# A change to a kernel

A Trainium2 kernel in Tile for eight cores. Each change is traced through the code before it is run; then its result is given, and at the end why.

## The inputs

From the reference program:

~~~python
D_MODEL = 1024
BATCH = 1
SEQ = 256
DEPTH = 2
D_MIX = D_MODEL
D_POOL = D_MIX // 2
D_HGRN = D_MIX - D_POOL
POOL_WINDOWS = (2, 4, 8, 16)
N_POOL_GROUPS = len(POOL_WINDOWS)
POOL_GROUP_DIM = D_POOL // N_POOL_GROUPS
HGRN_HEADS = 4
HGRN_HEAD_DIM = D_HGRN // HGRN_HEADS
CHUNK = 64
D_IN = D_POOL + 4 * D_HGRN
D_FF = ((8 * D_MODEL // 3 + 127) // 128) * 128
ALPHA = (2.0 * DEPTH) ** 0.25
BETA = (8.0 * DEPTH) ** -0.25
LN_EPS = 1e-5
RMS_EPS = 1e-6
kernel_name = "macaron_pool_hgrn2_deepnorm_hybrid"
_drawn_inputs = setup_float32
def setup_float32(seed: int = 0) -> dict:
    key = jax.random.key(0)
    ks = jax.random.split(key, 16)
    nrm = jax.random.normal
    f32 = jnp.float32
    x = nrm(ks[0], (BATCH, SEQ, D_MODEL), f32)
    w_in = nrm(ks[1], (DEPTH, D_MODEL, D_IN), f32) * D_MODEL ** -0.5
    pool_w = nrm(ks[2], (DEPTH, N_POOL_GROUPS, POOL_GROUP_DIM, POOL_GROUP_DIM), f32) * POOL_GROUP_DIM ** -0.5
    pool_scale = 1.0 + 0.02 * nrm(ks[3], (DEPTH, D_POOL), f32)
    lb_param = 0.5 * nrm(ks[4], (DEPTH, D_HGRN), f32)
    hgrn_norm_g = 1.0 + 0.02 * nrm(ks[5], (DEPTH, HGRN_HEAD_DIM), f32)
    w_out = nrm(ks[6], (DEPTH, D_MIX, D_MODEL), f32) * (D_MIX ** -0.5 * BETA)
    ffn1_gate = nrm(ks[7], (DEPTH, D_MODEL, D_FF), f32) * D_MODEL ** -0.5
    ffn1_up = nrm(ks[8], (DEPTH, D_MODEL, D_FF), f32) * D_MODEL ** -0.5
    ffn1_down = nrm(ks[9], (DEPTH, D_FF, D_MODEL), f32) * (D_FF ** -0.5 * BETA)
    ffn2_gate = nrm(ks[10], (DEPTH, D_MODEL, D_FF), f32) * D_MODEL ** -0.5
    ffn2_up = nrm(ks[11], (DEPTH, D_MODEL, D_FF), f32) * D_MODEL ** -0.5
    ffn2_down = nrm(ks[12], (DEPTH, D_FF, D_MODEL), f32) * (D_FF ** -0.5 * BETA)
    ln_g = 1.0 + 0.02 * nrm(ks[13], (DEPTH, 3, D_MODEL), f32)
    ln_b = 0.02 * nrm(ks[14], (DEPTH, 3, D_MODEL), f32)
    return {"x": x, "w_in": w_in, "pool_w": pool_w, "pool_scale": pool_scale, "lb_param": lb_param,
            "hgrn_norm_g": hgrn_norm_g, "w_out": w_out, "ffn1_gate": ffn1_gate, "ffn1_up": ffn1_up,
            "ffn1_down": ffn1_down, "ffn2_gate": ffn2_gate, "ffn2_up": ffn2_up, "ffn2_down": ffn2_down,
            "ln_g": ln_g, "ln_b": ln_b}
def setup_float32(seed=0):
    import zlib
    import numpy as np
    out = dict(_drawn_inputs(seed))
    spreads = {}
    factors = {'pool_scale': 8.0, 'hgrn_norm_g': 8.0}
    for name, (base, spread) in spreads.items():
        noise = np.random.default_rng([zlib.crc32(name.encode()), seed]).standard_normal(out[name].shape)
        drawn = base * np.exp(spread * noise) if base else spread * noise
        out[name] = __import__('jax').numpy.asarray(drawn.astype(out[name].dtype))
    for name, factor in factors.items():
        out[name] = (out[name] * factor).astype(out[name].dtype)
    return out
def setup_inputs():
    return {k: jnp.asarray(v).astype(jnp.bfloat16) for k, v in setup_float32(0).items()}
~~~

## The kernel

This version passes the check below.

~~~python
import ml_dtypes
import numpy as np
from concourse import mybir
import concourse.bass as bass
AF = mybir.ActivationFunctionType
ALU = mybir.AluOpType
BF = mybir.dt.bfloat16
F32 = mybir.dt.float32
I32 = mybir.dt.int32
ET = mybir.EngineType
GROUPS = [list(range(8))]
ALPHA = 4.0 ** 0.25
ALPHA_HI = float(np.float32(ALPHA).astype(ml_dtypes.bfloat16))
ALPHA_LO = ALPHA - ALPHA_HI
LN_EPS = 1e-5
RMS_EPS = 1e-6
FCH = [(0, 128), (128, 128), (256, 96)]
NLEV = 6
def input_shard_spec():
    ax = ("core_a", "core_b", "hbm")
    col = (None, None, ax)
    row = (None, ax, None)
    return {
        "ffn1_gate": col, "ffn1_up": col, "ffn1_down": row,
        "ffn2_gate": col, "ffn2_up": col, "ffn2_down": row,
    }
def _const_table():
    eye = np.eye(128, dtype=np.float32)
    s = np.arange(128)
    a = s[:, None] % 32
    b = np.arange(32)[None, :]
    masks = [(a == b)]
    for l in range(1, NLEV):
        m = 2 ** (l - 1)
        masks.append(((a // m) % 2 == 0) & (b // m == a // m + 1))
    msk = np.stack(masks, 1).astype(np.float32).reshape(128, NLEV * 32)
    blk = (s[:, None] // 32 == np.arange(128)[None, :] // 32).astype(np.float32)
    return np.concatenate(
        [eye, 0.5 * eye, ALPHA_HI * eye, ALPHA_LO * eye,
         np.ones((128, 128), np.float32), msk, blk], 1).astype(ml_dtypes.bfloat16)
def _stat_table():
    b = np.kron(np.eye(16), np.ones((8, 8))) / 1024
    eps = np.zeros((128, 2))
    eps[:, 1] = LN_EPS
    return np.concatenate([b, eps], 1).astype(np.float32)
def _pool_table():
    out = np.zeros((4, 128, 3, 128), np.float32)
    for g, w in enumerate((2, 4, 8, 16)):
        m = np.zeros((256, 256), np.float32)
        for t in range(256):
            lo = max(0, t - w + 1)
            m[lo:t + 1, t] = 1.0 / min(t + 1, w)
            m[t, t] -= 1.0
        out[g, :, 0] = m[:128, :128]
        out[g, :, 1] = m[128:, 128:]
        out[g, :, 2] = m[:128, 128:]
    return out.reshape(4 * 128, 3 * 128).astype(ml_dtypes.bfloat16)
def kernel(tc, ins, outs):
    nc = tc.nc
    V, A, P, T = nc.vector, nc.scalar, nc.gpsimd, nc.tensor
    pid = nc.partition_id()
    head = pid // 2
    other = pid + 1 - (pid % 2) * 2
    stab = nc.inline_tensor(_stat_table(), name="stab")
    ctab = nc.inline_tensor(_const_table(), name="ctab")
    ptab = nc.inline_tensor(_pool_table(), name="ptab")
    import contextlib
    st = contextlib.ExitStack()
    with st:
        sb = st.enter_context(tc.sbuf_pool(name="sb", bufs=1))
        wk = st.enter_context(tc.sbuf_pool(name="wk", bufs=1))
        ps = st.enter_context(tc.psum_pool(name="ps", bufs=2))
        ps1 = st.enter_context(tc.psum_pool(name="ps1", bufs=1))
        NC = 128 * 5 + NLEV * 32 + 128
        cst = sb.tile([128, NC], BF, name="cst")
        eye, half_eye = cst[:, 0:128], cst[:, 128:256]
        alpha_hi, alpha_lo = cst[:, 256:384], cst[:, 384:512]
        ones1 = cst[:, 512:640]
        msk = cst[:, 640:640 + NLEV * 32]
        blk = cst[:, 640 + NLEV * 32:NC]
        stt = sb.tile([128, 130], F32, name="stt")
        sumb, epsc = stt[:, 0:128], stt[:, 128:130]
        zero = sb.tile([128, 512], BF, name="zero")
        V.memset(zero[:], 0.0)
        pm = sb.tile([128, 3, 128], BF, name="pm")
        vec = sb.tile([128, 128], BF, name="vec")
        xin = sb.tile([128, 2, 1024], BF, name="xin")
        xv = ins["x"][0].rearrange("(h t) d -> t h d", h=2)
        dummy = sb.tile([128, 8], BF, name="dummy")
        A.activation(dummy[:], zero[:, 0:8], AF.Silu)
        nc.scalar.dma_start(out=cst[:, 0:128], in_=ctab[:, 0:128])
        nc.sync.dma_start(out=xin[:, 0, :], in_=xv[:, 0, :])
        V.memset(vec[:], 0.0)
        W, loads = {}, []
        def ld(cost, out, in_):
            loads.append((cost, out, in_))
        def load_ffn(l, f):
            wg = sb.tile([128, 8, 352], BF, name=f"wg{l}{f}")
            wu = sb.tile([128, 8, 352], BF, name=f"wu{l}{f}")
            wd = sb.tile([128, 3, 1024], BF, name=f"wd{l}{f}")
            g = ins[f"ffn{f}_gate"][l].rearrange("(k p) f -> p k f", p=128)
            u = ins[f"ffn{f}_up"][l].rearrange("(k p) f -> p k f", p=128)
            for k in (0, 4):
                ld(1.1, wg[:, k:k + 4, :], g[:, k:k + 4, :])
            if (l, f) == (0, 1):
                ld(0.8, xin[:, 1, :], xv[:, 1, :])
            for k in (0, 4):
                ld(1.1, wu[:, k:k + 4, :], u[:, k:k + 4, :])
            d = ins[f"ffn{f}_down"][l]
            for k in range(2):
                ld(0.8, wd[:, k, :], d[128 * k:128 * k + 128, :])
            ld(0.6, wd[0:96, 2, :], d[256:352, :])
            W[l, f] = (wg, wu, wd)
        def load_mix(l):
            w = ins["w_in"][l].rearrange("(k p) f -> p k f", p=128)
            wf = sb.tile([128, 8, 128], BF, name=f"wf{l}")
            wq = sb.tile([128, 8, 128], BF, name=f"wq{l}")
            wsg = sb.tile([128, 8, 64], BF, name=f"wsg{l}")
            wvu = sb.tile([128, 8, 256], BF, name=f"wvu{l}")
            wo = sb.tile([128, 1024], BF, name=f"wo{l}")
            pw = sb.tile([128, 64], BF, name=f"pw{l}")
            ld(1.45, wf[:], w[:, :, bass.ds(head * 128 + 1024, 128)])
            ld(1.45, wq[:], w[:, :, bass.ds(head * 128 + 512, 128)])
            ld(0.73, wvu[:, :, 0:64], w[:, :, bass.ds(pid * 64 + 1536, 64)])
            ld(0.73, wvu[:, :, 64:128], w[:, :, bass.ds(other * 64 + 1536, 64)])
            ld(1.45, wvu[:, :, 128:256], w[:, :, bass.ds(head * 128, 128)])
            ld(0.73, wsg[:], w[:, :, bass.ds(pid * 64 + 2048, 64)])
            pwv = ins["pool_w"][l].rearrange("g c d -> (g c) d")
            ld(0.1, pw[:], pwv[bass.ds(head * 128, 128), bass.ds((pid % 2) * 64, 64)])
            if l == 0:
                ld(0.3, pm[:], ptab[:, :].rearrange("(g s) (k t) -> g s k t", g=4, k=3)[bass.ds(head, 1)].squeeze(0))
            ld(0.38, wo[0:64, :], ins["w_out"][l][bass.ds(pid * 64 + 512, 64), :])
            ld(0.38, wo[64:128, :], ins["w_out"][l][bass.ds(pid * 64, 64), :])
            W[l, "m"] = (wf, wq, wsg, wvu, wo, pw)
        def issue(us, dep=None):
            while loads and us > 0:
                cost, out, in_ = loads.pop(0)
                i = nc.sync.dma_start(out=out, in_=in_)
                if dep is not None:
                    tc.add_manual_dep(i.ins, dep.ins.name, mybir.DependencyInfo(
                        mybir.DependencyClass.Sync, mybir.DependencyReason.DATA), reason="pace")
                us -= cost
        load_ffn(0, 1)
        issue(100)
        nc.scalar.dma_start(out=cst[:, 128:NC], in_=ctab[:, 128:NC])
        nc.scalar.dma_start(out=stt[:], in_=stab[:, :])
        nc.scalar.dma_start(out=vec[0:48, :], in_=ins["ln_g"].rearrange("l i (q f) -> (l i q) f", q=8))
        nc.scalar.dma_start(out=vec[48:96, :], in_=ins["ln_b"].rearrange("l i (q f) -> (l i q) f", q=8))
        nc.scalar.dma_start(out=vec[96:98, :], in_=ins["lb_param"][:, bass.ds(head * 128, 128)])
        nc.scalar.dma_start(out=vec[98:100, 0:64], in_=ins["hgrn_norm_g"][:, bass.ds((pid % 2) * 64, 64)])
        nc.scalar.dma_start(out=vec[98:100, 64:128], in_=ins["pool_scale"][:, bass.ds(pid * 64, 64)])
        load_mix(0)
        issue(1.4)
        load_ffn(0, 2)
        load_ffn(1, 1)
        load_mix(1)
        load_ffn(1, 2)
        vecT = sb.tile([128, 128], F32, name="vecT")
        lbt = sb.tile([128, 2], F32, name="lbt")
        lbc = sb.tile([128, 2], F32, name="lbc")
        gtab = {}
        def setup_vec():
            p = ps1.tile([128, 512], F32, tag="z", name="vps")
            T.matmul(p[:, 0:128], vec[:], eye, start=True, stop=True)
            A.copy(vecT[:], p[:, 0:128])
            V.tensor_tensor(lbt[:, 0:1], vecT[:, 97:98], vecT[:, 96:97], op=ALU.subtract)
            A.activation(lbt[:, 1:2], lbt[:, 0:1], AF.Tanh, scale=0.5)
            V.tensor_scalar(lbc[:, 0:1], lbt[:, 1:2], -0.25, 0.25, op0=ALU.mult, op1=ALU.add)
            V.tensor_scalar(lbc[:, 1:2], lbt[:, 1:2], 0.25, 0.75, op0=ALU.mult, op1=ALU.add)
        def setup_tab(cols):
            p = ps1.tile([128, 512], F32, tag="z", name="vps")
            for j, col in enumerate(cols):
                sel = sb.tile([128, 128], BF, name=f"sel{col}")
                P.tensor_copy(sel[:].rearrange("p (t q) -> p t q", q=8), erep(col))
                T.matmul(p[:, 128 * j:128 * j + 128], sel[:], vec[:], start=True, stop=True)
            t = sb.tile([128, len(cols), 128], BF, name=f"gtab{cols[0]}")
            A.copy(t[:].rearrange("p a b -> p (a b)"), p[:, 0:128 * len(cols)])
            for j, col in enumerate(cols):
                gtab[col] = t[:, j, :]
        def erep(col):
            return eye[:, col:col + 8].unsqueeze(1).broadcast_to([128, 16, 8])
        wm = {}
        for h in range(2):
            for i in range(8):
                n = max(64 >> i, 1)
                t = sb.tile([128, n, 4], F32, name=f"wm{h}_{i}")
                V.memset(t[:], 1.0)
                wm[h, i] = t
        sbig = {}
        for h in range(2):
            t = sb.tile([128, 128], BF, name=f"sbig{h}")
            P.memset(t[:], 0.0)
            sbig[h] = t
        xT, xown = {}, {}
        def load_x(h):
            xT[h] = sb.tile([128, 128, 8], BF, name=f"xT0{h}")
            for q4 in range(2):
                p = ps1.tile([128, 512], F32, tag=("z", "mx")[q4], name="xps")
                for j in range(4):
                    q = q4 * 4 + j
                    T.matmul(p[:, j * 128:(j + 1) * 128], xin[:, h, q * 128:(q + 1) * 128], eye, start=True, stop=True)
                for j in range(2):
                    q = q4 * 4 + j * 2
                    dst = xT[h][:, :, q:q + 2].rearrange("p t q -> p q t")
                    src = p[:, j * 256:(j + 1) * 256].rearrange("p (q t) -> p q t", q=2)
                    if q4:
                        V.tensor_copy(dst, src)
                    else:
                        A.copy(dst, src)
            xown[h] = sb.tile([128, 128], BF, name=f"xo0{h}")
            P.tensor_copy(xown[h][:], xT[h][:].rearrange("p t q -> p (t q)")[:, bass.ds(pid * 128, 128)])
        def filler(n):
            p = ps1.tile([128, 512], F32, tag="mx", name="fill")
            for _ in range(n):
                T.matmul(p[:], zero[:, 0:128], zero[:], start=True, stop=True)
        sent = {}
        def send(cc, k, l, i, h, part):
            recv = bufs["rv", l, i, h]
            inc = cc.remote_dma_broadcast_einops(recv[:], part[:], remote_sem=cc.sems[2 * k],
                                                 rearrange="R (S t) (q f) -> S (t q) R f", sizes=dict(S=8, q=8))
            cc.wait_inc(cc.sems[2 * k], inc, acquire=[recv[:]])
        def x1(l, i, h, ident):
            recv = bufs["rv", l, i, h]
            z = ps1.tile([128, 512], F32, tag="z", name="z")
            T.matmul(z[:, 0:128], xown[h][:], alpha_hi, start=True, stop=False)
            T.matmul(z[:, 0:128], xown[h][:], alpha_lo, start=False, stop=False)
            for r in range(8):
                T.matmul(z[:, 0:128], ident, recv[:, r, :], start=False, stop=(r == 7))
            st = wk.tile([128, 2], F32, tag=f"st{h}", name="st")
            jk = wk.tile([128, 128], BF, tag=f"jk{h}", name="jk")
            A.activation(jk[:], z[:, 0:128], AF.Copy, accum_out=st[:, 0:1])
            A.activation(jk[:], z[:, 0:128], AF.Square, accum_out=st[:, 1:2])
            sent[h] = (z, st)
        def x2a(l, i, h):
            z, st = sent[h]
            T.matmul(z[:, 128:130], sumb, st[:], start=True, stop=True)
            mb = wk.tile([128, 2], F32, tag=f"mb{h}", name="mb")
            v = wk.tile([128, 1], F32, tag=f"var{h}", name="var")
            rstd = wk.tile([128, 1], F32, tag=f"rs{h}", name="lnr")
            z3 = wk.tile([128, 128], F32, tag=f"z3{h}", name="z3")
            V.tensor_tensor(mb[:], z[:, 128:130], epsc, op=ALU.add)
            V.scalar_tensor_tensor(v[:], mb[:, 0:1], mb[:, 0:1], mb[:, 1:2], op0=ALU.mult, op1=ALU.subtract, reverse1=True)
            P.tensor_tensor(rstd[:], v[:], mhalf[:], op=ALU.pow)
            col = (l * 3 + i) * 8
            V.scalar_tensor_tensor(z3[:], z[:, 0:128], mb[:, 0:1], gtab[col], op0=ALU.subtract, op1=ALU.mult)
            sent[h] = (z, z3, rstd)
        def x2b(cc, k, l, i, h):
            ag = cc.sems[2 * k + 1]
            s, z3, rstd = sent[h]
            col = 48 + (l * 3 + i) * 8
            xo = sb.tile([128, 128], BF, name=f"xo{l}{i}{h}")
            if l == 1 and i == 2:
                last_op = V.scalar_tensor_tensor(xo[:], z3[:], rstd[:], gtab[col], op0=ALU.mult, op1=ALU.add)
                nat = bufs["ag", l, i, h]
                inc = cc.remote_dma_broadcast_einops(nat[:], xo[:], remote_sem=ag, repeat="R (t q) f -> S (R t) (q f)", sizes=dict(q=8))
                cc.wait_inc(ag, inc, acquire=[nat[:]])
                nc.sync.dma_start(out=outs[0][0, 128 * h:128 * h + 128, :], in_=nat[:])
            else:
                zn = wk.tile([128, 128], BF, tag=f"zn{h}", name="zn")
                V.tensor_scalar(zn[:], z3[:], rstd[:], None, op0=ALU.mult)
                T.matmul(s[:, 256:384], vec[:], erep(col), start=True, stop=False)
                T.matmul(s[:, 256:384], zn[:], eye, start=False, stop=True)
                last_op = V.tensor_copy(xo[:], s[:, 256:384])
                xt = bufs["ag", l, i, h]
                inc = cc.remote_dma_broadcast_einops(xt[:].rearrange("p (r t) q -> p r (t q)", r=8), xo[:], remote_sem=ag,
                                                     repeat="R p f -> S p R f")
                cc.wait_inc(ag, inc, acquire=[xt[:]])
                xT[h], xown[h] = xt, xo
            issue(1.8, last_op)
        def evac(part, c, dn):
            o = part[:, c * 256:(c + 1) * 256]
            return V.tensor_copy(o, dn[:, 0:256]) if c % 2 == 0 else A.copy(o, dn[:, 0:256])
        def ffn(cc, k, l, f, h):
            wg, wu, wd = W[l, f]
            i = 0 if f == 1 else 2
            hT = wk.tile([128, 3, 128], BF, tag=f"hT{h}", name="hT")
            x = xT[h]
            gus = [None] * 3
            def mm(j, a, ks):
                o, n = FCH[j]
                for q in ks:
                    T.matmul(gus[j][0:n, a, :], (wg, wu)[a][:, q, o:o + n], x[:, :, q], start=(q == 0), stop=(q == 7))
            def act(j):
                n = FCH[j][1]
                sg = wk.tile([128, 128], BF, tag=f"sg{h}{j}", name="sg")
                A.activation(sg[0:n, :], gus[j][0:n, 0, :], AF.Silu)
                V.tensor_tensor(hT[0:n, j, :], gus[j][0:n, 1, :], sg[0:n, :], op=ALU.mult)
            first = (l, f) == (0, 1)
            for j in range(3):
                if first and h:
                    gus[j] = ps.tile([128, 2, 128], F32, tag="dn", name="gu", bufs=3)
                else:
                    gus[j] = ps.tile([128, 2, 128], F32, tag="gu", name="gu", bufs=3)
                if not first:
                    mm(j, 0, range(4))
                    yield
                    mm(j, 0, range(4, 8))
                    yield
                    mm(j, 1, range(4))
                    yield
                    mm(j, 1, range(4, 8))
                    act(j)
                    yield
            if first:
                for a in range(2):
                    for ks in (range(0, 4), range(4, 8)):
                        for j in range(3):
                            mm(j, a, ks)
                    yield
                for j in range(3):
                    act(j)
            part = wk.tile([128, 1024], BF, tag=f"part{h}", name="part")
            dns = {}
            def down(c, js):
                if c not in dns:
                    dns[c] = ps.tile([128, 512], F32, tag="dn", name="dn", bufs=3)
                for j in js:
                    n = FCH[j][1]
                    T.matmul(dns[c][:, 0:256], hT[0:n, j, :], wd[0:n, j, c * 256:(c + 1) * 256], start=(j == 0), stop=(j == 2))
                return evac(part, c, dns[c]) if 2 in js else None
            down(0, (0, 1))
            down(1, (0, 1))
            down(0, (2,))
            down(1, (2,))
            if not first:
                yield
            down(2, (0, 1, 2))
            e = down(3, (0, 1, 2))
            send(cc, k, l, i, h, part)
            issue(1.8, e)
            yield
            x1(l, i, h, half_eye)
            yield
            x2a(l, i, h)
            yield
            x2b(cc, k, l, i, h)
            yield
        carry = {}
        def mixer(cc, k, l, h):
            wf, wq, wsg, wvu, wo, pw = W[l, "m"]
            x = xT[h]
            QA = wk.tile([128, 9, 128], BF, tag=f"QA{h}", name="QA")
            KB = wk.tile([128, 9, 128], BF, tag=f"KB{h}", name="KB")
            fp = ps.tile([128, 2, 128], F32, tag="gu", name="fp", bufs=3)
            for q in range(8):
                T.matmul(fp[:, 0, :], wf[:, q, :], x[:, :, q], start=(q == 0), stop=(q == 7))
            for q in range(8):
                T.matmul(fp[:, 1, :], wq[:, q, :], x[:, :, q], start=(q == 0), stop=(q == 7))
            th = wk.tile([128, 128], F32, tag=f"th{h}", name="th")
            A.activation(th[:], fp[:, 0, :], AF.Tanh, scale=0.5)
            fg = wm[h, 0][:, :, 1:3]
            th3 = th[:].rearrange("p (n e) -> p n e", e=2)
            kb3 = KB[:, 0, :]
            if l == 0:
                V.tensor_scalar(fg, th3, 0.5, 0.5, op0=ALU.mult, op1=ALU.add)
                V.tensor_scalar(kb3, th[:], -0.5, 0.5, op0=ALU.mult, op1=ALU.add)
            else:
                kf = wk.tile([128, 128], F32, tag=f"kf{h}", name="kf")
                V.tensor_scalar(fg, th3, lbc[:, 0:1], lbc[:, 1:2], op0=ALU.mult, op1=ALU.add)
                V.tensor_scalar(kf[:], th[:], -1.0, 1.0, op0=ALU.mult, op1=ALU.add)
                V.tensor_tensor(kb3, kf[:], lbc[:, 0:1].to_broadcast([128, 128]), op=ALU.mult)
            A.activation(QA[:, 0, :], fp[:, 1, :], AF.Copy, scale=128.0 ** -0.5)
            V.tensor_tensor(QA[:, 1, :].rearrange("p (n e) -> p n e", e=2), QA[:, 0, :].rearrange("p (n e) -> p n e", e=2), fg, op=ALU.mult)
            P.tensor_copy(KB[:, 1, :], KB[:, 0, :])
            yield
            vp = ps.tile([128, 512], F32, tag="dn", name="vp", bufs=3)
            for q in range(8):
                T.matmul(vp[:, 0:256], x[:, :, q], wvu[:, q, :], start=(q == 0), stop=(q == 7))
            gp = ps.tile([128, 2, 128], F32, tag="gu", name="gp", bufs=3)
            for q in range(8):
                T.matmul(gp[0:64, 0, :], wsg[:, q, :], x[:, :, q], start=(q == 0), stop=(q == 7))
            vu = wk.tile([128, 256], BF, tag=f"vu{h}", name="vu")
            A.copy(vu[:], vp[:, 0:256])
            sg = wk.tile([128, 128], BF, tag=f"sgm{h}", name="sgm")
            A.activation(sg[0:64, :], gp[0:64, 0, :], AF.Silu)
            pp = ps.tile([128, 2, 128], F32, tag="gu", name="pp", bufs=3)
            T.matmul(pp[:, 0, :], vu[:, 128:256], pm[:, h, :], start=True, stop=(h == 0))
            if h == 1:
                T.matmul(pp[:, 0, :], carry["vu"][:, 128:256], pm[:, 2, :], start=False, stop=True)
            pt = wk.tile([128, 128], BF, tag=f"pt{h}", name="pt")
            A.copy(pt[:], pp[:, 0, :])
            T.matmul(pp[64:128, 1, :], pw[:], pt[:], start=True, stop=True)
            yT = wk.tile([128, 128], BF, tag=f"yT{h}", name="yT")
            A.activation(yT[64:128, :], pp[64:128, 1, :], AF.Copy, scale=vecT[64:128, 98 + l:99 + l])
            yield
            for i in range(7):
                m = 1 << i
                w = wm[h, i]
                n = 64 >> i
                if i < 6:
                    wn = wm[h, i + 1]
                    V.tensor_tensor(wn[:, :, 1:3], w[:, :, 1].rearrange("p (n e) -> p n e", e=2),
                                    w[:, :, 2].rearrange("p (n e) -> p n e", e=2), op=ALU.mult)
                lv = i + 1
                sh = [128, n, 2, m]
                def v4(tile, lev):
                    return tile[:, lev, :].rearrange("p (n e m) -> p n e m", e=2, m=m)
                V.tensor_tensor(v4(QA, lv + 1), v4(QA, lv), w[:, :, 0:2].unsqueeze(3).broadcast_to(sh), op=ALU.mult)
                P.tensor_tensor(v4(KB, lv + 1), v4(KB, lv), w[:, :, 2:4].unsqueeze(3).broadcast_to(sh), op=ALU.mult)
            yield
            sp = ps1.tile([128, NLEV, 32], F32, tag="mx", name="sp")
            for lv in range(NLEV):
                for b in range(4):
                    c = slice(32 * b, 32 * b + 32)
                    T.matmul(sp[c, lv, :], KB[:, lv, c], QA[:, lv, c], start=True, stop=True)
            sm = wk.tile([128, NLEV, 32], BF, tag=f"sm{h}", name="sm")
            V.tensor_tensor(sm[:].rearrange("p l t -> p (l t)"), sp[:].rearrange("p l t -> p (l t)"), msk, op=ALU.mult)
            sd = wk.tile([128, 32], F32, tag=f"sd{h}", name="sd")
            V.tensor_reduce(sd[:], sm[:].rearrange("p l t -> p t l"), axis=mybir.AxisListType.X, op=ALU.add)
            sx = wk.tile([128, 128], BF, tag=f"sx{h}", name="sx")
            V.tensor_tensor(sx[:].rearrange("p (a t) -> p a t", a=4), sd[:].unsqueeze(1).broadcast_to([128, 4, 32]),
                            blk.rearrange("p (a t) -> p a t", a=4), op=ALU.mult)
            bp = ps.tile([128, 2, 128], F32, tag="dn", name="bp", bufs=3)
            T.matmul(bp[0:32, 0, 32:64], KB[:, 6, 0:32], QA[:, 6, 32:64], start=True, stop=True)
            T.matmul(bp[64:96, 0, 96:128], KB[:, 6, 64:96], QA[:, 6, 96:128], start=True, stop=True)
            T.matmul(bp[0:64, 0, 64:128], KB[:, 7, 0:64], QA[:, 7, 64:128], start=True, stop=True)
            A.copy(sbig[h][0:32, 32:64], bp[0:32, 0, 32:64])
            A.copy(sbig[h][64:96, 96:128], bp[64:96, 0, 96:128])
            A.copy(sbig[h][0:64, 64:128], bp[0:64, 0, 64:128])
            if h == 1:
                T.matmul(bp[:, 1, :], carry["k"], QA[:, 8, :], start=True, stop=True)
                sc = wk.tile([128, 128], BF, tag="sc", name="sc")
                A.copy(sc[:], bp[:, 1, :])
            yield
            op = ps.tile([128, 2, 128], F32, tag="gu", name="op", bufs=3)
            T.matmul(op[:, 0, :], vu[:, 0:128], sx[:], start=True, stop=False)
            T.matmul(op[:, 0, :], vu[:, 0:128], sbig[h][:], start=False, stop=(h == 0))
            if h == 1:
                T.matmul(op[:, 0, :], carry["vu"][:, 0:128], sc[:], start=False, stop=True)
            if h == 0:
                carry["k"], carry["vu"] = KB[:, 8, :], vu
            o2 = wk.tile([128, 128], BF, tag=f"o2{h}", name="o2")
            A.activation(o2[:], op[:, 0, :], AF.Square)
            og = wk.tile([128, 128], BF, tag=f"og{h}", name="og")
            V.scalar_tensor_tensor(og[0:64, :], op[0:64, 0, :], vecT[0:64, 98 + l:99 + l], sg[0:64, :], op0=ALU.mult, op1=ALU.mult)
            rs = ps1.tile([128, 512], F32, tag="mx", name="rs")
            T.matmul(rs[:, 0:1], o2[:], ones1[:, 0:1], start=True, stop=True)
            yield
            rv = wk.tile([128, 1], F32, tag=f"rvv{h}", name="rvv")
            V.tensor_scalar(rv[:], rs[:, 0:1], 1.0 / 128, RMS_EPS, op0=ALU.mult, op1=ALU.add)
            rstd = wk.tile([128, 1], F32, tag=f"rstd{h}", name="rstd")
            P.tensor_tensor(rstd[:], rv[:], mhalf[:], op=ALU.pow)
            dg = wk.tile([128, 128], BF, tag=f"dg{h}", name="dg")
            V.tensor_tensor(dg[:], eye, rstd[:].to_broadcast([128, 128]), op=ALU.mult)
            T.matmul(rs[0:64, 128:256], ones1[:, 0:64], dg[:], start=True, stop=True)
            V.tensor_tensor(yT[0:64, :], og[0:64, :], rs[0:64, 128:256], op=ALU.mult)
            part = wk.tile([128, 1024], BF, tag=f"part{h}", name="part")
            for c in range(4):
                dn = ps.tile([128, 512], F32, tag="dn", name="dn", bufs=3)
                T.matmul(dn[:, 0:256], yT[:], wo[:, c * 256:(c + 1) * 256], start=True, stop=True)
                e = evac(part, c, dn)
            send(cc, k, l, 1, h, part)
            issue(1.8, e)
            yield
            x1(l, 1, h, eye)
            yield
            x2a(l, 1, h)
            yield
            x2b(cc, k, l, 1, h)
            yield
        bufs = {}
        for l in range(2):
            for i in range(3):
                for h in range(2):
                    bufs["rv", l, i, h] = sb.tile([128, 8, 128], BF, name=f"rv{l}{i}{h}")
                    if (l, i) == (1, 2):
                        bufs["ag", l, i, h] = sb.tile([128, 1024], BF, name=f"nat{h}")
                    else:
                        bufs["ag", l, i, h] = sb.tile([128, 128, 8], BF, name=f"xT{l}{i}{h}")
        mhalf = sb.tile([128, 1], F32, name="mhalf")
        V.memset(mhalf[:], -0.5)
        with tc.collective(replica_groups=GROUPS, sems=24, shared_outs=[b[:] for b in bufs.values()]) as cc, \
                tc.manual_schedule(engines={ET.PE}):
            def go(g, n=1):
                for _ in range(n):
                    next(g)
            def tail(new, old):
                go(new, 9); go(old)
                go(new, 3); go(old)
                go(new); go(old)
                go(new)
            filler(7)
            load_x(0)
            fa, fb = ffn(cc, 0, 0, 1, 0), ffn(cc, 1, 0, 1, 1)
            go(fa)
            load_x(1)
            go(fb)
            go(fa)
            setup_vec()
            setup_tab((0, 8, 16))
            setup_tab((24, 32, 40, 88))
            go(fb)
            go(fa)
            go(fb)
            go(fa, 3)
            for l in range(2):
                if l == 1:
                    fb = ffn(cc, 7, l, 1, 1)
                    tail(fb, fa)
                ma = mixer(cc, 6 * l + 2, l, 0)
                mb = mixer(cc, 6 * l + 3, l, 1)
                go(ma, 2); go(fb)
                go(ma); go(fb, 2)
                go(ma, 2)
                go(mb, 1); go(ma)
                go(mb, 1); go(ma)
                go(mb, 1); go(ma, 2)
                go(mb, 3)
                fa = ffn(cc, 6 * l + 4, l, 2, 0)
                tail(fa, mb)
                fb = ffn(cc, 6 * l + 5, l, 2, 1)
                tail(fb, fa)
                if l == 0:
                    fa = ffn(cc, 6, 1, 1, 0)
                    tail(fa, fb)
                else:
                    go(fb, 3)
~~~

## The check

Each version is built for the chip and then run in the instruction-level simulator with its race detector on. The run must end, and the outputs must be finite and agree with the reference within bounds. A version can fail by a data race, a semaphore race, a deadlock, NaN or inf, wrong values, a read of memory that it has not written, or a refusal by the build. The simulator fills memory that was never written with NaN and refuses most reads of bytes that still belong to an earlier tile. Tile gives a tile its slot at its first write; tiles of one tag take their slots in the order in which the code first writes them, while other ready work may be reordered; a deadlock over slots is found when the kernel is built.

## Change 1, to the kernel above

~~~diff
--- before.py
+++ after.py
@@ -16,6 +16,7 @@
 RMS_EPS = 1e-6
 FCH = [(0, 128), (128, 128), (256, 96)]
 NLEV = 6
+AG_LOADS = {(0, 0, 0): 3.3, (0, 0, 1): 3.0, (0, 1, 0): 3.2, (1, 0, 1): 2.2, (1, 1, 0): 3.2}
 def input_shard_spec():
     ax = ("core_a", "core_b", "hbm")
     col = (None, None, ax)
@@ -34,10 +35,9 @@
         m = 2 ** (l - 1)
         masks.append(((a // m) % 2 == 0) & (b // m == a // m + 1))
     msk = np.stack(masks, 1).astype(np.float32).reshape(128, NLEV * 32)
-    blk = (s[:, None] // 32 == np.arange(128)[None, :] // 32).astype(np.float32)
     return np.concatenate(
         [eye, 0.5 * eye, ALPHA_HI * eye, ALPHA_LO * eye,
-         np.ones((128, 128), np.float32), msk, blk], 1).astype(ml_dtypes.bfloat16)
+         np.ones((128, 128), np.float32), msk], 1).astype(ml_dtypes.bfloat16)
 def _stat_table():
     b = np.kron(np.eye(16), np.ones((8, 8))) / 1024
     eps = np.zeros((128, 2))
@@ -71,13 +71,12 @@
         wk = st.enter_context(tc.sbuf_pool(name="wk", bufs=1))
         ps = st.enter_context(tc.psum_pool(name="ps", bufs=2))
         ps1 = st.enter_context(tc.psum_pool(name="ps1", bufs=1))
-        NC = 128 * 5 + NLEV * 32 + 128
+        NC = 128 * 5 + NLEV * 32
         cst = sb.tile([128, NC], BF, name="cst")
         eye, half_eye = cst[:, 0:128], cst[:, 128:256]
         alpha_hi, alpha_lo = cst[:, 256:384], cst[:, 384:512]
         ones1 = cst[:, 512:640]
-        msk = cst[:, 640:640 + NLEV * 32]
-        blk = cst[:, 640 + NLEV * 32:NC]
+        msk = cst[:, 640:NC]
         stt = sb.tile([128, 130], F32, name="stt")
         sumb, epsc = stt[:, 0:128], stt[:, 128:130]
         zero = sb.tile([128, 512], BF, name="zero")
@@ -142,13 +141,14 @@
                 us -= cost
         load_ffn(0, 1)
         issue(100)
-        nc.scalar.dma_start(out=cst[:, 128:NC], in_=ctab[:, 128:NC])
-        nc.scalar.dma_start(out=stt[:], in_=stab[:, :])
-        nc.scalar.dma_start(out=vec[0:48, :], in_=ins["ln_g"].rearrange("l i (q f) -> (l i q) f", q=8))
-        nc.scalar.dma_start(out=vec[48:96, :], in_=ins["ln_b"].rearrange("l i (q f) -> (l i q) f", q=8))
-        nc.scalar.dma_start(out=vec[96:98, :], in_=ins["lb_param"][:, bass.ds(head * 128, 128)])
-        nc.scalar.dma_start(out=vec[98:100, 0:64], in_=ins["hgrn_norm_g"][:, bass.ds((pid % 2) * 64, 64)])
-        nc.scalar.dma_start(out=vec[98:100, 64:128], in_=ins["pool_scale"][:, bass.ds(pid * 64, 64)])
+        def late_consts():
+            nc.scalar.dma_start(out=cst[:, 128:NC], in_=ctab[:, 128:NC])
+            nc.scalar.dma_start(out=stt[:], in_=stab[:, :])
+            nc.scalar.dma_start(out=vec[0:48, :], in_=ins["ln_g"].rearrange("l i (q f) -> (l i q) f", q=8))
+            nc.scalar.dma_start(out=vec[48:96, :], in_=ins["ln_b"].rearrange("l i (q f) -> (l i q) f", q=8))
+            nc.scalar.dma_start(out=vec[96:98, :], in_=ins["lb_param"][:, bass.ds(head * 128, 128)])
+            nc.scalar.dma_start(out=vec[98:100, 0:64], in_=ins["hgrn_norm_g"][:, bass.ds((pid % 2) * 64, 64)])
+            nc.scalar.dma_start(out=vec[98:100, 64:128], in_=ins["pool_scale"][:, bass.ds(pid * 64, 64)])
         load_mix(0)
         issue(1.4)
         load_ffn(0, 2)
@@ -266,7 +266,7 @@
                                                      repeat="R p f -> S p R f")
                 cc.wait_inc(ag, inc, acquire=[xt[:]])
                 xT[h], xown[h] = xt, xo
-            issue(1.8, last_op)
+            issue(AG_LOADS.get((l, i, h), 0), last_op)
         def evac(part, c, dn):
             o = part[:, c * 256:(c + 1) * 256]
             return V.tensor_copy(o, dn[:, 0:256]) if c % 2 == 0 else A.copy(o, dn[:, 0:256])
@@ -327,7 +327,7 @@
             down(2, (0, 1, 2))
             e = down(3, (0, 1, 2))
             send(cc, k, l, i, h, part)
-            issue(1.8, e)
+            issue(1.4 if first else 3.4, e)
             yield
             x1(l, i, h, half_eye)
             yield
@@ -340,7 +340,7 @@
             wf, wq, wsg, wvu, wo, pw = W[l, "m"]
             x = xT[h]
             QA = wk.tile([128, 9, 128], BF, tag=f"QA{h}", name="QA")
-            KB = wk.tile([128, 9, 128], BF, tag=f"KB{h}", name="KB")
+            KB = wk.tile([128, 8, 128], BF, tag=f"KB{h}", name="KB")
             fp = ps.tile([128, 2, 128], F32, tag="gu", name="fp", bufs=3)
             for q in range(8):
                 T.matmul(fp[:, 0, :], wf[:, q, :], x[:, :, q], start=(q == 0), stop=(q == 7))
@@ -361,18 +361,34 @@
                 V.tensor_tensor(kb3, kf[:], lbc[:, 0:1].to_broadcast([128, 128]), op=ALU.mult)
             A.activation(QA[:, 0, :], fp[:, 1, :], AF.Copy, scale=128.0 ** -0.5)
             V.tensor_tensor(QA[:, 1, :].rearrange("p (n e) -> p n e", e=2), QA[:, 0, :].rearrange("p (n e) -> p n e", e=2), fg, op=ALU.mult)
-            P.tensor_copy(KB[:, 1, :], KB[:, 0, :])
+            for i in range(7):
+                m = 1 << i
+                w = wm[h, i]
+                n = 64 >> i
+                if i < 6:
+                    wn = wm[h, i + 1]
+                    V.tensor_tensor(wn[:, :, 1:3], w[:, :, 1].rearrange("p (n e) -> p n e", e=2),
+                                    w[:, :, 2].rearrange("p (n e) -> p n e", e=2), op=ALU.mult)
+                sh = [128, n, 2, m]
+                def v4(tile, lev):
+                    return tile[:, lev, :].rearrange("p (n e m) -> p n e m", e=2, m=m)
+                if i < 6 or h == 1:
+                    V.tensor_tensor(v4(QA, i + 2), v4(QA, i + 1), w[:, :, 0:2].unsqueeze(3).broadcast_to(sh), op=ALU.mult)
+                if i < 6 or h == 0:
+                    P.tensor_tensor(v4(KB, i + 1), v4(KB, i), w[:, :, 2:4].unsqueeze(3).broadcast_to(sh), op=ALU.mult)
+            yield
+            gp = ps.tile([128, 2, 128], F32, tag="gu", name="gp", bufs=3)
+            for q in range(8):
+                T.matmul(gp[0:64, 0, :], wsg[:, q, :], x[:, :, q], start=(q == 0), stop=(q == 7))
+            sg = wk.tile([128, 128], BF, tag=f"sgm{h}", name="sgm")
+            A.activation(sg[0:64, :], gp[0:64, 0, :], AF.Silu)
             yield
             vp = ps.tile([128, 512], F32, tag="dn", name="vp", bufs=3)
             for q in range(8):
                 T.matmul(vp[:, 0:256], x[:, :, q], wvu[:, q, :], start=(q == 0), stop=(q == 7))
-            gp = ps.tile([128, 2, 128], F32, tag="gu", name="gp", bufs=3)
-            for q in range(8):
-                T.matmul(gp[0:64, 0, :], wsg[:, q, :], x[:, :, q], start=(q == 0), stop=(q == 7))
             vu = wk.tile([128, 256], BF, tag=f"vu{h}", name="vu")
             A.copy(vu[:], vp[:, 0:256])
-            sg = wk.tile([128, 128], BF, tag=f"sgm{h}", name="sgm")
-            A.activation(sg[0:64, :], gp[0:64, 0, :], AF.Silu)
+            yield
             pp = ps.tile([128, 2, 128], F32, tag="gu", name="pp", bufs=3)
             T.matmul(pp[:, 0, :], vu[:, 128:256], pm[:, h, :], start=True, stop=(h == 0))
             if h == 1:
@@ -383,37 +399,17 @@
             yT = wk.tile([128, 128], BF, tag=f"yT{h}", name="yT")
             A.activation(yT[64:128, :], pp[64:128, 1, :], AF.Copy, scale=vecT[64:128, 98 + l:99 + l])
             yield
-            for i in range(7):
-                m = 1 << i
-                w = wm[h, i]
-                n = 64 >> i
-                if i < 6:
-                    wn = wm[h, i + 1]
-                    V.tensor_tensor(wn[:, :, 1:3], w[:, :, 1].rearrange("p (n e) -> p n e", e=2),
-                                    w[:, :, 2].rearrange("p (n e) -> p n e", e=2), op=ALU.mult)
-                lv = i + 1
-                sh = [128, n, 2, m]
-                def v4(tile, lev):
-                    return tile[:, lev, :].rearrange("p (n e m) -> p n e m", e=2, m=m)
-                V.tensor_tensor(v4(QA, lv + 1), v4(QA, lv), w[:, :, 0:2].unsqueeze(3).broadcast_to(sh), op=ALU.mult)
-                P.tensor_tensor(v4(KB, lv + 1), v4(KB, lv), w[:, :, 2:4].unsqueeze(3).broadcast_to(sh), op=ALU.mult)
-            yield
             sp = ps1.tile([128, NLEV, 32], F32, tag="mx", name="sp")
             for lv in range(NLEV):
                 for b in range(4):
                     c = slice(32 * b, 32 * b + 32)
-                    T.matmul(sp[c, lv, :], KB[:, lv, c], QA[:, lv, c], start=True, stop=True)
+                    T.matmul(sp[c, lv, :], KB[:, max(lv - 1, 0), c], QA[:, lv, c], start=True, stop=True)
             sm = wk.tile([128, NLEV, 32], BF, tag=f"sm{h}", name="sm")
             V.tensor_tensor(sm[:].rearrange("p l t -> p (l t)"), sp[:].rearrange("p l t -> p (l t)"), msk, op=ALU.mult)
-            sd = wk.tile([128, 32], F32, tag=f"sd{h}", name="sd")
-            V.tensor_reduce(sd[:], sm[:].rearrange("p l t -> p t l"), axis=mybir.AxisListType.X, op=ALU.add)
-            sx = wk.tile([128, 128], BF, tag=f"sx{h}", name="sx")
-            V.tensor_tensor(sx[:].rearrange("p (a t) -> p a t", a=4), sd[:].unsqueeze(1).broadcast_to([128, 4, 32]),
-                            blk.rearrange("p (a t) -> p a t", a=4), op=ALU.mult)
             bp = ps.tile([128, 2, 128], F32, tag="dn", name="bp", bufs=3)
-            T.matmul(bp[0:32, 0, 32:64], KB[:, 6, 0:32], QA[:, 6, 32:64], start=True, stop=True)
-            T.matmul(bp[64:96, 0, 96:128], KB[:, 6, 64:96], QA[:, 6, 96:128], start=True, stop=True)
-            T.matmul(bp[0:64, 0, 64:128], KB[:, 7, 0:64], QA[:, 7, 64:128], start=True, stop=True)
+            T.matmul(bp[0:32, 0, 32:64], KB[:, 5, 0:32], QA[:, 6, 32:64], start=True, stop=True)
+            T.matmul(bp[64:96, 0, 96:128], KB[:, 5, 64:96], QA[:, 6, 96:128], start=True, stop=True)
+            T.matmul(bp[0:64, 0, 64:128], KB[:, 6, 0:64], QA[:, 7, 64:128], start=True, stop=True)
             A.copy(sbig[h][0:32, 32:64], bp[0:32, 0, 32:64])
             A.copy(sbig[h][64:96, 96:128], bp[64:96, 0, 96:128])
             A.copy(sbig[h][0:64, 64:128], bp[0:64, 0, 64:128])
@@ -423,12 +419,15 @@
                 A.copy(sc[:], bp[:, 1, :])
             yield
             op = ps.tile([128, 2, 128], F32, tag="gu", name="op", bufs=3)
-            T.matmul(op[:, 0, :], vu[:, 0:128], sx[:], start=True, stop=False)
-            T.matmul(op[:, 0, :], vu[:, 0:128], sbig[h][:], start=False, stop=(h == 0))
+            T.matmul(op[:, 0, :], vu[:, 0:128], sbig[h][:], start=True, stop=False)
             if h == 1:
-                T.matmul(op[:, 0, :], carry["vu"][:, 0:128], sc[:], start=False, stop=True)
+                T.matmul(op[:, 0, :], carry["vu"][:, 0:128], sc[:], start=False, stop=False)
+            for lv in range(NLEV):
+                for b in range(4):
+                    c = slice(32 * b, 32 * b + 32)
+                    T.matmul(op[:, 0, c], vu[c, 0:128], sm[c, lv, :], start=False, stop=(lv == NLEV - 1 and b == 3))
             if h == 0:
-                carry["k"], carry["vu"] = KB[:, 8, :], vu
+                carry["k"], carry["vu"] = KB[:, 7, :], vu
             o2 = wk.tile([128, 128], BF, tag=f"o2{h}", name="o2")
             A.activation(o2[:], op[:, 0, :], AF.Square)
             og = wk.tile([128, 128], BF, tag=f"og{h}", name="og")
@@ -444,13 +443,14 @@
             V.tensor_tensor(dg[:], eye, rstd[:].to_broadcast([128, 128]), op=ALU.mult)
             T.matmul(rs[0:64, 128:256], ones1[:, 0:64], dg[:], start=True, stop=True)
             V.tensor_tensor(yT[0:64, :], og[0:64, :], rs[0:64, 128:256], op=ALU.mult)
+            yield
             part = wk.tile([128, 1024], BF, tag=f"part{h}", name="part")
             for c in range(4):
                 dn = ps.tile([128, 512], F32, tag="dn", name="dn", bufs=3)
                 T.matmul(dn[:, 0:256], yT[:], wo[:, c * 256:(c + 1) * 256], start=True, stop=True)
                 e = evac(part, c, dn)
             send(cc, k, l, 1, h, part)
-            issue(1.8, e)
+            issue(3.4, e)
             yield
             x1(l, 1, h, eye)
             yield
@@ -474,24 +474,25 @@
             def go(g, n=1):
                 for _ in range(n):
                     next(g)
-            def tail(new, old):
-                go(new, 9); go(old)
+            def tail(new, old, n=5):
+                go(new, n); go(old)
                 go(new, 3); go(old)
-                go(new); go(old)
+                go(new, 10 - n); go(old)
                 go(new)
             filler(7)
             load_x(0)
             fa, fb = ffn(cc, 0, 0, 1, 0), ffn(cc, 1, 0, 1, 1)
             go(fa)
             load_x(1)
+            late_consts()
             go(fb)
             go(fa)
+            go(fb)
+            go(fa)
+            go(fb)
             setup_vec()
             setup_tab((0, 8, 16))
             setup_tab((24, 32, 40, 88))
-            go(fb)
-            go(fa)
-            go(fb)
             go(fa, 3)
             for l in range(2):
                 if l == 1:
@@ -499,15 +500,24 @@
                     tail(fb, fa)
                 ma = mixer(cc, 6 * l + 2, l, 0)
                 mb = mixer(cc, 6 * l + 3, l, 1)
-                go(ma, 2); go(fb)
-                go(ma); go(fb, 2)
+                go(ma)
+                go(fb)
                 go(ma, 2)
-                go(mb, 1); go(ma)
-                go(mb, 1); go(ma)
-                go(mb, 1); go(ma, 2)
-                go(mb, 3)
+                go(fb)
+                go(ma)
+                go(fb)
+                go(ma, 2)
+                go(mb, 2)
+                go(ma, 2)
+                go(mb, 2)
+                go(ma)
+                go(mb)
+                go(ma)
+                go(mb)
+                go(ma)
+                go(mb, 2)
                 fa = ffn(cc, 6 * l + 4, l, 2, 0)
-                tail(fa, mb)
+                tail(fa, mb, 8)
                 fb = ffn(cc, 6 * l + 5, l, 2, 1)
                 tail(fb, fa)
                 if l == 0:
~~~

### Trace

1. Hunks in order.
 - `AG_LOADS` is new; it sets load pacing per `(l, i, h)`.
 - `blk` leaves the constant table; `NC` becomes 832 and `msk` is `cst[:, 640:NC]`.
 - Seven scalar-queue DMAs (`cst[:, 128:NC]`, `stt`, `vec`) move into `late_consts()`.
 - `issue` budgets change in `x2b`, `ffn` and `mixer`.
 - `KB` shrinks from 9 levels to 8; its copied level 1 goes and all reads shift.
 - The scan moves into mixer step 1, with two products conditional on `h`.
 - `gp`, `vp` and `pp` become separate steps, and another yield precedes `part`.
 - `sd` and `sx` go; `op` instead takes 24 matmuls of `vu[c, 0:128]` against `sm[c, lv, :]`.
 - `tail` and the main order change; the setup calls move later.

2. Table width. Five 128-wide blocks plus 6·32 give 832 columns, equal to the new `NC`. The only user of `blk` was the removed `sx`. SBUF use shrinks.

3. Are the constants written before they are read? `late_consts()` follows `load_x(1)`. Earlier steps use only `eye` (`cst[:, 0:128]`, loaded at the top), `zero` and `xin`. The first reads of the moved bytes are in `setup_vec` (`vec`), `x1` (`alpha_hi`, `alpha_lo`, `half_eye`), `x2a` (`sumb`, `epsc`) and the mixer (`msk`, `ones1`), all later in the code. `V.memset(vec[:], 0.0)` still precedes the `vec` DMAs, and `vec[100:128]` keeps its zeros. `setup_tab` precedes `go(fa, 3)`, whose second step is the first `gtab` read. This closes on trace order, which Tile's dependencies follow.

4. Does the new pacing leave any weight load untraced at its first read?
 - `issue(1.4)` issues `wf0` (1.45). `fa` step 3 issues `wq0`. `fb` step 3 issues two `wvu` pieces.
 - `(0,0,0)` with 3.3 takes 1.45, 0.73, 0.1, 0.3, 0.38, 0.38, ending at -0.04: mixer 0 is complete before `go(ma)`, by 0.04 of budget.
 - `(0,0,1)` with 3.0 takes three ffn(0,2) loads. `ma`'s send with 3.4 takes the other four and one of ffn(1,1).
 - `(0,1,0)` with 3.2 takes three more; `mb`'s send takes `wd11` and `wf1`.
 - The two ffn(0,2) sends take `wq1`, three `wvu1`, then `wsg1`, `pw1`, two `wo1` and both `wg12` pieces.
 - The ffn(1,1) sends take 1.1, 1.1, 0.8, 0.8, then 0.6. The list is empty before mixer 1.
 Every load precedes its reader.

5. Generator counts. A non-first ffn has 12+1+1+3 = 17 steps. `tail` with n=5 gives 5+3+5+1 = 14, and with n=8 gives 8+3+2+1 = 14, with three `old` steps each. The first ffn has 2+1+3 = 6. The mixer now has 11; `ma` runs 1, 2, 1, 2, 2, 1, 1, 1 = 11, and `mb` runs 2, 2, 1, 1, 2 = 8, then three in `tail`. No generator overruns or is left short.

6. Slots. Tag `mx` has one slot: `sp` of `ma` (step 5), `rs` of `ma` (6 to 7), `sp` of `mb` (5), `rs` of `mb` (6 to 7). `ma` step 7 comes before `mb` step 5, so no PE cycle forms. Tag `z`: setup ends before `x1`, and each `x1`..`x2b` triple ends before another starts. In the first ffn `fb` holds all three `dn` slots while `fa`'s `down` follows on PE; the slots are freed by `fb`'s `act`, which needs only `fb` step 2, earlier on PE, and ACT and DVE are not held to manual order. That closes.

7. Scan indices. At i=0, QA level 2 comes from level 1 and KB level 1 from level 0; i=3 gives QA 5 from 4 and KB 4 from 3; i=5 gives QA 7 and KB 6; i=6 gives QA 8 for h=1 only and KB 7 for h=0 only. Old KB level n is new level n-1, and old levels 0 and 1 were equal. `KB[:, max(lv - 1, 0), c]`, the 5, 5, 6 in `bp` and `KB[:, 7, :]` in `carry` all match. The level left unwritten for each h is never read: h=0 never reads QA 8, h=1 never reads KB 7.

8. Carry. `ma` step 6 sets `carry`; `mb` first reads it in step 4, after `ma` step 8. The `vu0` and `KB0` slots are rewritten only in layer 1.

9. New accumulation in `op`. The `sbig` matmul has `start=True` over all 128 columns and sets their written-bits, so each later `start=False` matmul on `op[:, 0, c]` adds. The sum over s in block b and over `lv` equals the old `sx` product, with less rounding. Values are right if the matmuls land one after another.

10. Do they land one after another? `vu[c, 0:128]` with c = 32b..32b+31 has K=32 and M=128. The row tile follows from the operand's start partition: rows 0, 32, 64, 96 for b = 0..3, all legal starts. Each output `op[:, 0, c]` covers all four quadrants of one bank, `op` being one `gu` tile. For lv=0, b=0 writes columns 0..31 from row tile 0, b=1 columns 32..63 from row tile 32, and so on; at lv=1 row tile 0 follows row tile 96 in the same bank. No other engine's instruction, hence no semaphore wait, lies between the 24.

11. Does queue order or disjointness close that? The Trainium skill's TensorE page has matmuls in distinct row groups running concurrently, starts about 4 ns apart, while completion keeps program order. Its PSUM page says two TensorE writes from different row tiles of one tiling mode into one bank × quadrant raise the collision error at four or more fp32 columns, and that software must synchronize them. Here each writes 32 columns. Disjoint columns do not help, since the conflict is by bank × quadrant. Tile leaves two TensorE instructions to queue order and does not cover this case.

12. Is there a precedent in the old code? `sp[c, lv, :]` and `bp` contract over all 128 partitions and split by output partition, so they are column tiles in different quadrants, which may share a bank. `hT[0:96]` starts at row 0. The removed `sx` matmul used K=128. The row-tiled writes are new, and occur for both h and both layers.

13. Weighing. Loads, constants, step counts, slots, level shifts and arithmetic close. The one fault found is the unsynchronized row-tile writes into `op`'s bank, present on every schedule from `ma`'s sixth step. The remaining doubt is whether the simulator models concurrency inside the array; if it runs PE matmuls strictly one by one, the values come out right. The forecast is a PSUM bank conflict.

Verdict before the run: it fails with a data race (chance of passing: 42 in 100).

### Result

The version failed with a data race.

~~~text
concourse.bass_interp.WorkerRaceCondition: Worker process crashed during simulation: 1 (exit code 1), 2 (exit code 1), 3 (exit code 1), 4 (exit code 1), 5 (exit code 1), 6 (exit code 1), 7 (exit code 1), 8 (exit code 1)
Worker 1 raised bass_rust.PsumBankConflict: PSUM bank conflict (core 0): PE WRITE(op_662) and the earlier PE WRITE(op_662) both use PSUM bank 0, partitions 0-31, and nothing orders them: the earlier instruction is PE instruction #478 and engine PE is only synchronized with PE instructions through #474. PSUM collision: two Tensor Engine matmuls from different row tiles (stationary operands at SBUF partitions 0 and 32, tiling mode 32x128) write the same PSUM bank quadrant (partitions 0-127 and 0-127) without ordering. The PE array runs different row tiles of one tiling mode concurrently; on trn2 [cut]
Prior Instruction I-664 :  PE Matmult wait:S[DVE_88]>=62 out=[dt.float32@op_662_set:[[256, 128], [1, 32]]] in=[dt.bfloat16@sm_653_set:[[192, 32], [1, 32]], dt.bfloat16@vu_599_set:[[256, 32], [1, 128]]] start_tensor_calc=False stop_tensor_calc=False tile_size=(32, 128) tile_position=(0, 0) ldweights=False  layer=timed_kernel
Current Instruction I-665 :  PE Matmult out=[dt.float32@op_662_set+32:[[256, 128], [1, 32]]] in=[dt.bfloat16@sm_653_set+6144:[[192, 32], [1, 32]], dt.bfloat16@vu_599_set+8192:[[256, 32], [1, 128]]] start_tensor_calc=False stop_tensor_calc=False tile_size=(32, 128) tile_position=(32, 0) ldweights=False  layer=timed_kernel
Prior Instruction Traceback:
File "kernel.py", line 509, in kernel
go(ma, 2)
File "kernel.py", line 476, in go
next(g)
File "kernel.py", line 428, in mixer
T.matmul(op[:, 0, c], vu[c, 0:128], sm[c, lv, :], start=False, stop=(lv == NLEV - 1 and b == 3))
~~~

## Trying a fix

Steps 10 and 11 found this fault. The message names PE WRITE(op_662) twice in PSUM bank 0: I-664 reads `sm_653_set` and `vu_599_set` at tile_position=(0, 0), I-665 at (32, 0), tiling mode 32x128. The traceback gives line 428, the added `vu[c, 0:128]` matmul.

~~~diff
--- before.py
+++ after.py
@@ -187,9 +187,12 @@
                 V.memset(t[:], 1.0)
                 wm[h, i] = t
-        sbig = {}
+        sbig, smz = {}, {}
         for h in range(2):
             t = sb.tile([128, 128], BF, name=f"sbig{h}")
             P.memset(t[:], 0.0)
             sbig[h] = t
+            t = sb.tile([128, NLEV, 128], BF, name=f"smz{h}")
+            P.memset(t[:], 0.0)
+            smz[h] = t
         xT, xown = {}, {}
         def load_x(h):
@@ -405,6 +408,8 @@
                     c = slice(32 * b, 32 * b + 32)
                     T.matmul(sp[c, lv, :], KB[:, max(lv - 1, 0), c], QA[:, lv, c], start=True, stop=True)
-            sm = wk.tile([128, NLEV, 32], BF, tag=f"sm{h}", name="sm")
-            V.tensor_tensor(sm[:].rearrange("p l t -> p (l t)"), sp[:].rearrange("p l t -> p (l t)"), msk, op=ALU.mult)
+            sm = smz[h]
+            for b in range(4):
+                c = slice(32 * b, 32 * b + 32)
+                V.tensor_tensor(sm[c, :, c], sp[c, :, :], msk[c, :].rearrange("p (l t) -> p l t", l=NLEV), op=ALU.mult)
             bp = ps.tile([128, 2, 128], F32, tag="dn", name="bp", bufs=3)
             T.matmul(bp[0:32, 0, 32:64], KB[:, 5, 0:32], QA[:, 6, 32:64], start=True, stop=True)
@@ -424,7 +429,5 @@
                 T.matmul(op[:, 0, :], carry["vu"][:, 0:128], sc[:], start=False, stop=False)
             for lv in range(NLEV):
-                for b in range(4):
-                    c = slice(32 * b, 32 * b + 32)
-                    T.matmul(op[:, 0, c], vu[c, 0:128], sm[c, lv, :], start=False, stop=(lv == NLEV - 1 and b == 3))
+                T.matmul(op[:, 0, :], vu[:, 0:128], sm[:, lv, :], start=False, stop=(lv == NLEV - 1))
             if h == 0:
                 carry["k"], carry["vu"] = KB[:, 7, :], vu
~~~

Every matmul into `op` now contracts over all 128 partitions, so no two row tiles meet in its bank. Zeros outside the diagonal blocks keep the sum, and the `sbig` matmul still opens the group. The two `smz` tiles take 3072 bytes per partition against 768 freed; a rough total near 190 KiB fits. The zeros survive layer 1, which rewrites only diagonal blocks. What remains is a fault that the early stop hid, in the new schedule or pacing. Chance of passing: 88 in 100.

The patched version passed the check.

The run confirms that the level products and the block placement agree with the reference, and it is clean of races; the patched version was not run on a chip. The patch cures the fault: the six level matmuls use the full array height, so no row tiles meet in the bank. The level sum stays in PSUM. The patch gives up the single mask multiply, now four, the unpadded `sm`, and the 32-row matmuls. No other printed matmul starts its contraction at different partitions.

## Why change 1 failed

By the Trainium skill's PSUM page, different row tiles may not write one bank × quadrant at once, disjoint columns included, and software must order them; Tile gives two TensorE instructions queue order only. Before the change, `vu[:, 0:128]` by `sx[:]` contracted over all 128 partitions, so there were no row tiles to order. A chip would fail too: that page measured error 1004 for such writes at four or more fp32 columns.

The trace in hindsight. Steps 10 and 11 decided it, and they hold.

Step 12 is false in "column tiles in different quadrants" as regards `bp`: `bp[0:64, 0, 64:128]` covers quadrants 0 and 1, and `bp[0:32, 0, 32:64]` also lies in quadrant 0. `sp` too writes the same quadrants again at each level. All of these matmuls contract over all 128 partitions, so they are not different row tiles.

Step 3 is false in "Earlier steps use only `eye`", `zero` and `xin`: `go(fa)` before `late_consts()` also reads `wg` and `xT[0]`. `late_consts()` loads neither, so its conclusion stands.

Step 1 is false in "all reads shift": the `lv=0` read in `sp` stays at `KB` level 0, as step 7 has it.

Step 4 is false in "by 0.04 of budget": the six loads cost 3.34 against a budget of 3.3, and `issue` takes the last one because 0.34 is still left before it. The loads taken are as the step says, so its conclusion stands.

Step 13's doubt is settled: the simulator's check does treat different row tiles as concurrent. The patched version passed with the new loads, step order and level shifts left as they were, which bears out the conclusions drawn on them.

To carry over. When a full-height matmul is split into slices of the contraction partitions, check whether slices starting at different 32-row offsets write the same PSUM bank and quadrant with no wait between them. Disjoint columns and PE queue order do not protect them.
